# A change to a kernel

A Trainium2 kernel in Tile. Each change is traced through the code before it is run; then its result is given, and at the end why.

## The inputs

From the reference program:

~~~python
D_MODEL = 1024
BATCH = 1
SEQ = 2048
DEPTH = 1
N_MIXERS = 2
D_RNN = 1280
LRU_BLOCKS = 16
LRU_BLOCK_W = D_RNN // LRU_BLOCKS
CONV_W = 4
LRU_C = 8.0
N_HEADS = 16
N_KV_HEADS = 4
HEAD_DIM = 64
GROUP = N_HEADS // N_KV_HEADS
WINDOW = 128
ATT_BLOCK = WINDOW
Q_DIM = N_HEADS * HEAD_DIM
KV_DIM = N_KV_HEADS * HEAD_DIM
QKV_DIM = Q_DIM + 2 * KV_DIM
N_GROUPS = 4
EXPERTS_PER_GROUP = 8
N_EXPERTS = N_GROUPS * EXPERTS_PER_GROUP
TOP_K = 2
D_EXPERT = 512
MOE_BLOCK = 128
ALPHA = (2 * DEPTH) ** 0.25
BETA = (8 * DEPTH) ** -0.25
LN_EPS = 1e-5
N_REC_LAYERS = (DEPTH + N_MIXERS - 1) // N_MIXERS
N_ATT_LAYERS = DEPTH // N_MIXERS
kernel_name = 'hybrid_rglru_swa_sink_alibi_hmoe'
~~~

The reference program's inputs, by name, type and shape:

~~~text
x: float32 [1, 2048, 1024]
rec_w_in: float32 [1, 1024, 2560]
rec_conv_w: float32 [1, 4, 1280]
rec_conv_b: float32 [1, 1280]
rec_w_r: float32 [1, 16, 80, 80]
rec_b_r: float32 [1, 1280]
rec_w_i: float32 [1, 16, 80, 80]
rec_b_i: float32 [1, 1280]
rec_lambda: float32 [1, 1280]
rec_w_out: float32 [1, 1280, 1024]
att_w_qkv: float32 [0, 1024, 1536]
att_sinks: float32 [0, 16]
att_w_o: float32 [0, 1024, 1024]
moe_w_group: float32 [1, 1024, 4]
moe_b_group: float32 [1, 4]
moe_w_expert: float32 [1, 1024, 32]
moe_b_expert: float32 [1, 32]
moe_w1: float32 [1, 32, 1024, 512]
moe_w3: float32 [1, 32, 1024, 512]
moe_w2: float32 [1, 32, 512, 1024]
ln_g: float32 [1, 2, 1024]
ln_b: float32 [1, 2, 1024]
~~~

## The kernel

This version passes the check below. Parts that the changes do not touch are left out, as marked.

~~~python
from contextlib import ExitStack
import concourse.bass as bass
import concourse.tile as tile
from concourse import mybir
from concourse.masks import make_identity
F32 = mybir.dt.float32
F16 = mybir.dt.float16
I32 = mybir.dt.int32
U32 = mybir.dt.uint32
AF = mybir.ActivationFunctionType
OP = mybir.AluOpType
AX = mybir.AxisListType
PSUM = bass.MemoryType.PSUM
P = 128
S = 2048
D = 1024
KD = D // P
R = 1280
NT = R // P
TC = 512
CH = [(0, 512), (512, 512), (1024, 512), (1536, 256), (1792, 256)]
# ... lines 22 to 29 left out
NE = 32
NG = 4
EG = 8
F = 512
KF = F // P
NTOK = S // P
TE = S + P
RX = 1.0 / ALPHA
XQ = 4
LOGIT_PAD = -1e30
STATIC = 2
# ... lines 41 to 50 stand in the diff
NOV = 64
ON_POOL = range(1, 24, 3)
SPARE = (10, 11)
PASSES = ((0, 0), (0, 1), (1, 0))
def sides(j):
    lo = (P * j) // BW * BW
    hi = -(-(P * (j + 1)) // BW) * BW
    out = []
    if lo < P * j:
        out.append((j - 1, lo - P * (j - 1), P))
    if hi > P * (j + 1):
        out.append((j + 1, 0, hi - P * (j + 1)))
    return out
NSIDE = [sum(b - a for _, a, b in sides(j)) for j in range(NT)]
WIDE = [j for j in range(NT) if 3 * NSIDE[j] > P]
# ... lines 66 to 74 left out
class Buf:
    def __init__(b, tag):
        b.tag, b.left, b.taken, b.free = tag, 0, False, 0.0
class Plan:
    LAT = {"PE": 0.25, "ACT": 0.2, "DVE": 0.2, "SP": 1.0, "POOL": 1.0, "-": 0.0}
    PRE = {"SP": 0.65, "POOL": 1.6}
# ... lines 81 to 85 left out
    def __init__(s, slots):
        s.slots, s.ops, s.last, s.fence = slots, [], {}, 0.0
    def op(s, eng, us, emit, after=(), behind=(), dma=0.0, uses=(), want=1e9, table=None, kind=None, alt=None, fence=None):
        o = Plan.Op()
        o.eng, o.us, o.emit, o.dma, o.want, o.table = eng, us, emit, dma, want, table
        o.alt, o.fence = alt, fence
        o.after, o.behind, o.uses = list(after), list(behind), list(uses)
        if kind:
            if kind in s.last:
                o.behind.append(s.last[kind])
            s.last[kind] = o
        for b in o.uses:
            b.left += 1
        o.next, o.start, o.end, o.i = [], None, None, len(s.ops)
        for a in o.after + o.behind:
            a.next.append(o)
        s.ops.append(o)
        return o
    def ready(s, o, free):
        t = s.fence if o.fence == "r" else 0.0
        for a in o.behind:
            if a.start is None:
                return None
            t = max(t, a.start)
        for a in o.after:
            if a.end is None:
                return None
            t = max(t, a.end + (0.02 if a.eng == o.eng and not a.dma else s.LAT[a.eng]))
        n = {}
        for b in o.uses:
            if not b.taken:
                k = n[b.tag] = n.get(b.tag, -1) + 1
                f = free[b.tag][k] if k < len(free[b.tag]) else None
                if not isinstance(f, float):
# ... lines 120 to 122 left out
    def run(s):
        for o in reversed(s.ops):
            for n in o.next:
                w = n.want - o.us
                if o in n.after:
                    w -= s.LAT[o.eng] + (o.dma + s.PRE[o.eng] if o.dma else 0.0)
                o.want = min(o.want, w)
        wait = {e: sorted((o for o in s.ops if o.eng == e or o.alt and o.alt[0] == e), key=lambda o: (o.want, o.i)) for e in s.LAT}
        idle = dict.fromkeys(s.LAT, 0.0)
        free = {t: [0.0] * n for t, n in s.slots.items()}
        order, dma, table = [], 0.0, None
        while any(wait.values()):
            best = None
            for e in wait:
                top = None
                for o in wait[e][:80]:
# ... lines 139 to 141 left out
                    if t is None:
                        continue
                    t = max(t, idle[e])
                    if o.dma:
                        t = max(t, dma - s.AHEAD)
                    w = o.want
                    if o.table and not (table and table in o.table):
                        w += 3 * s.SWITCH
                    if top is None or (t, w) < top[:2] and not (w > top[1] + s.FAR and t + s.LONG * o.us > top[0]):
                        top = (t, w, o)
                if top and (best is None or top[0] < best[0]):
# ... lines 153 to 157 left out
            if e != o.eng:
                o.eng, o.us = o.alt
            o.start = t
            if o.table and not (table and table in o.table):
                table = o.table[0]
                t += s.SWITCH
            o.end = idle[o.eng] = t + o.us
            if o.dma:
                dma = o.end = max(dma, o.end + s.PRE[o.eng]) + o.dma
            if o.fence == "w":
                s.fence = max(s.fence, o.end + s.LAT[o.eng])
            for b in o.uses:
# ... lines 170 to 173 left out
                b.free = max(b.free, o.end + s.LAT[o.eng])
                if not b.left:
                    free[b.tag] = [b.free if x is b else x for x in free[b.tag]]
            order.append(o)
# ... lines 178 to 182 left out
def plan_setup(tc, io, k, cst):
    nc, plan = tc.nc, k.plan
# ... lines 185 to 189 left out
    k.before = t([P, P], F16, "before")
    k.earlier = t([NE, NE], F32, "earlier")
    k.ones = t([P, P], F16, "ones")
    k.rows = t([P, NTOK, 2, 4], I32, "rows")
# ... lines 194 to 199 left out
    k.pcol = t([P, 1], F32, "pcol")
# ... lines 201 to 205 left out
    k.due = t([P, NE], F32, "due")
# ... lines 207 to 214 left out
    def pool():
# ... lines 216 to 218 left out
        iota(k.iota32, [[1, NE]], 0, 0)
        iota(k.dif, [[1, P]], 0, -1)
        iota(k.pcol, [[1, 1]], 0, 1)
        iota(k.steps, [[P, NTOK]], 0, 0)
        for v, x in ((k.ones, 1.0), (k.rows, 0), (k.msum[:, 0], 0.0), (empty, 0), (empty[:, :, 1], 2 * S)):
            nc.gpsimd.memset(v, x)
        for j in range(2):
            for i in range(2):
                nc.gpsimd.iota(k.rows[:, :, j, i], pattern=[[P, NTOK]], base=0, channel_multiplier=1)
        for r in range(NE):
# ... lines 229 to 235 stand in the diff
            for g in range(P // w):
                nc.gpsimd.memset(k.part[w, n][g * w:(g + 1) * w], float(g))
    def derived():
        nc.gpsimd.tensor_copy(k.identh, k.ident)
        nc.gpsimd.tensor_scalar(k.before, k.dif, 0.0, None, op0=OP.is_gt)
        nc.gpsimd.tensor_scalar(k.earlier, k.dif[:NE, :NE], 0.0, None, op0=OP.is_lt)
        for b, i in ((k.bonus_row, k.iota32[:NE]), (k.bonus_col, k.pcol[:NE])):
            nc.gpsimd.tensor_scalar(b, i, -1.0, float(STATIC), op0=OP.mult, op1=OP.add)
            nc.gpsimd.tensor_scalar(b, b, 0.0, 2.0 * S, op0=OP.max, op1=OP.mult)
        for i, (w, n) in enumerate(kinds):
            if n < w:
                pc, sl = k.part[w, n], part[:, i, 2:3]
                for g in range(P // w):
                    rows = slice(g * w, (g + 1) * w)
                    nc.gpsimd.tensor_scalar(sl[rows], k.pcol[rows], float(g * w + n), 2.0 * S * P / w, op0=OP.is_ge,
                                            op1=OP.mult)
                nc.gpsimd.tensor_add(pc[:, 1:2], pc[:, 1:2], sl)
    def tables():
        tv = k.table.rearrange("(p a b) w -> p a (b w)", p=P, b=32)
        nc.sync.dma_start(tv, empty.rearrange("p b w -> p (b w)")[:, None, :].to_broadcast([P, tv.shape[1], P]))
    def router():
        nc.sync.dma_start(k.wrt, io["w_rt"])
        row = io["b_rt"]
        nc.sync.dma_start(k.brt, bass.AP(tensor=row.tensor, offset=row.offset, ap=[[0, P], [1, 40]]))
    a = plan.op("POOL", 12.0, pool, want=0.0)
    b = plan.op("POOL", 6.0, derived, [a], want=100.0)
    k.tables = plan.op("SP", 0.5, tables, [a], dma=4.0, want=120.0)
    k.router = plan.op("SP", 1.0, router, dma=0.5, want=110.0)
    k.set_up = [a, b]
EARLY = {"xraw": 2, "xt": 12, "wsp": 3, "xr": 1, "xc": 3, "xs": 3, "ge": 3, "nb": 2, "tg": 4, "ta": 2,
         "th": 2}
LATE = {"y": 10, "row": 4, "exs": 1, "rxT": 1, "route": 3}
CHOOSE = 2.5
PS1 = {"mm": 2, "ri": 2, "o": 2, "rt": 2}
class Recurrence:
    def __init__(s, tc, io, k, early, late, big, eps, lps):
        s.tc, s.nc, s.io, s.k, s.plan = tc, tc.nc, io, k, k.plan
# ... lines 273 to 283 left out
    def op(s, eng, us, emit, *a, late=False, big=False, kind=None, **kw):
        o = s.plan.op(eng, us, emit, *a, kind=kind or (eng, emit.__qualname__), **kw)
        if not late:
            s.early_ops.append(o)
        if big:
            s.big_ops.append(o)
        return o
    def vectors(s):
# ... lines 292 to 324 left out
        a = s.op("SP", 0.5, lambda: nc.sync.dma_start(vec, s.io["vec"]), dma=0.2)
        s.vec_ready = s.op("DVE", 0.5, scaled, [a])
        b = s.op("ACT", 0.4, exps, [a], table="e")
        b = s.op("DVE", 0.3, inverse, [b])
        s.decay_ready = s.op("POOL", 6.0, series, [b])
    def gate_weights(s):
# ... lines 331 to 335 left out
        for u0, u1 in ((0, 2), (2, 4), (4, NT)):
            sl, m = slice(u0, u1), u1 - u0
            for g, nm in ((0, "w_r"), (1, "w_i")):
                for side in (False, True):
                    raw, cell = Buf("row"), {}
# ... lines 341 to 345 left out
                    def lo(cell=cell, g=g, sl=sl, side=side, u0=u0, m=m):
                        raw = cell["raw"]
                        if not side:
                            nc.vector.scalar_tensor_tensor(wg[:, g, 1, sl], raw, WS, wg[:, g, 0, sl],
                                                           op0=OP.mult, op1=OP.subtract)
                            return
                        for i in range(m):
# ... lines 353 to 357 left out
                            nc.vector.scalar_tensor_tensor(o[p], raw[p, i], WS, wn[p, g, j],
                                                           op0=OP.mult, op1=OP.subtract)
                    a = s.op("SP", 0.5, load, dma=0.18 * m, uses=[raw])
# ... lines 361 to 364 left out
    def out_weights(s):
# ... lines 366 to 370 left out
        for j in range(NT):
            raw, cell = Buf("row"), {}
# ... lines 373 to 377 left out
            def lo(cell=cell, j=j):
                nc.vector.scalar_tensor_tensor(wo[:, 1, j], cell["raw"], WS, wo[:, 0, j], op0=OP.mult, op1=OP.subtract)
            a = s.op("SP", 0.5, load, dma=1.46, uses=[raw], late=True, kind="xrow")
# ... lines 381 to 383 left out
        def norms():
            for t, row in ((s.lng, s.io["ln_g"][0:1, :]), (s.lnb, s.io["ln_b"][0:1, :])):
                nc.sync.dma_start(t, bass.AP(tensor=row.tensor, offset=row.offset, ap=[[0, P], [1, D]]))
# ... lines 387 to 390 left out
        a = s.op("SP", 1.0, norms, dma=2.9, late=True)
        s.norm_ready = s.op("DVE", 1.2, scaled, [a], late=True)
    def load_x(s, c):
        nc = s.nc
        t0, n = CH[c]
        for d in range(KD):
            tag = "xraw" if c or d < 2 else "tg" if d < 6 else "ta"
            raw, xt, cell = Buf(tag), Buf("xt"), {}
# ... lines 399 to 410 left out
            a = s.op("SP", 0.5, load, dma=0.73 * n / TC, uses=[raw], kind="xraw")
            b = s.op("DVE" if c else "ACT", 0.4 * n / TC if c else act(n), hi, [a], uses=[raw, xt], kind="xhi")
            s.xt[c, d] = xt, [b, s.op("DVE", dve(n), lo, [b], uses=[raw, xt])]
    def load_w(s, c, j):
        nc = s.nc
        w, cell = Buf("wsp"), {}
# ... lines 417 to 422 left out
        def lo():
            t = s.tiles["w", c, j]
            nc.vector.scalar_tensor_tensor(t[:, 1], cell["raw"], WS, t[:, 0], op0=OP.mult, op1=OP.subtract)
# ... lines 426 to 430 left out
        if c:
            return w, [s.op("SP", 0.5, again, [s.kept[j]], dma=1.46, uses=[w], kind="whi")]
        raw = Buf("row")
        a = s.op("SP", 0.5, load, dma=1.46, uses=[raw], kind="wraw")
        b = s.op("ACT", act(D), hi, [a], uses=[raw, w], kind="whi")
        d = s.op("DVE", dve(D), lo, [b], uses=[raw, w])
        s.kept[j] = s.op("SP", 0.5, keep, [b, d], dma=1.46, uses=[w], kind="keep", want=s.at + 30.0)
        return w, [b, d]
    def group(s, c, q):
        n = TC // CH[c][1]
        return range(q * n, q * n + n)
    def halves(s, c, t, js):
        N = CH[c][1]
        return {j: t[..., i * N:(i + 1) * N] for i, j in enumerate(js)}
    def project(s, c, js, base, at):
        nc = s.nc
        p, us = Buf("mm"), 0.65 * CH[c][1] / TC
        for j in js:
# ... lines 449 to 451 left out
            for d0 in range(0, KD, n):
# ... lines 453 to 462 left out
                o = s.op("PE", us * n, mm, ws + [y for x in xs for y in x[1]], uses=[w, p] + [x[0] for x in xs],
                         want=at + us * d0, kind="proj")
# ... lines 465 to 467 left out
    def branch(s, c, js, at):
# ... lines 469 to 498 left out
        us = 2 * G * (0.08 + N / 787)
# ... lines 500 to 535 left out
    def gate(s, c, js, g, nb, nb_ops, at):
        nc, N = s.nc, CH[c][1]
        p, t, cell, out = Buf("ri"), Buf("tg"), {}, []
        for j, nb_op in zip(js, nb_ops):
# ... lines 540 to 557 left out
            us = (1.3 if j in WIDE else 0.87) * N / TC
# ... lines 559 to 561 left out
    def recur(s, c, js, at):
# ... lines 563 to 577 left out
        cut = lambda t: s.halves(c, t, js)
# ... lines 579 to 592 left out
        def root():
# ... lines 594 to 621 left out
        ys = [s.ys[sup, j] for j in js]
# ... lines 623 to 625 left out
    def out_tile(s, i, at):
# ... lines 627 to 629 left out
        row, st = Buf("row"), Buf("route")
# ... lines 631 to 652 left out
        def root():
# ... lines 654 to 657 left out
            nc.vector.scalar_tensor_tensor(z, z, cell["mv"][:, 0:1], s.lng, op0=OP.subtract, op1=OP.mult)
# ... lines 659 to 661 left out
            nc.vector.scalar_tensor_tensor(z, z, cell["sd"], s.lnb[:, h * 512:(h + 1) * 512], op0=OP.mult, op1=OP.add)
# ... lines 663 to 673 left out
        ys = [s.ys[c, j] for j in range(NT)]
# ... lines 675 to 693 left out
    def route(s, t, cell, x_ops, row, st, at):
# ... lines 695 to 750 left out
        def places():
# ... lines 752 to 756 left out
        def scatter(j):
            sc = nc.gpsimd.indirect_dma_start(
                out=k.table, out_offset=bass.IndirectOffsetOnAxis(ap=k.dest[:, t, j:j + 1], axis=0),
                in_=k.rows[:, t, j], in_offset=None, bounds_check=NE * TE - 1, oob_is_err=False)
            s.tc.declare_no_dep(sc.ins, group="scatter", reason="slots of different tokens differ")
            s.tc.add_to_no_dep_group("scatter", sc.ins)
        cs = []
        for h in range(2):
            p = Buf("rt")
            o = s.op("PE", 0.45, lambda h=h: transposes(h), [x_ops[h], *k.set_up], uses=[p, row, xT], want=at + 25.0,
                     kind="route", late=True)
            cs.append(s.op("ACT", 0.48, lambda h=h: copy(h), [o], uses=[p, xT], late=True, kind="rcopy"))
        before = []
        if t == FIRST:
            before = [s.room(k.chosen[-1], at + 20.0)]
        p = Buf("rt")
        o = s.op("PE", 1.64, logits, cs + [k.router], uses=[p, xT], want=at + 28.0, kind="route", late=True)
        c = s.op("DVE", CHOOSE, choose, [o, *before], uses=[p, st], late=True, kind="choose")
        k.chosen.append(c)
        m = s.op("DVE", 0.12, less, [c], uses=[st], late=True)
        e = s.op("ACT", 0.47, exps, [m], uses=[st], table="e", late=True)
        g = s.op("DVE", 0.66, gates, [e], uses=[st], late=True)
        p = Buf("rt")
        o = s.op("PE", 0.05, prefix, [c], uses=[p, st], want=at + 31.0, kind="route", late=True)
        d = s.op("DVE", 0.5, places, [o], uses=[p, st], late=True)
        for j in range(2):
            k.scattered.append(s.op("POOL", 1.05, lambda j=j: scatter(j), [d, g, k.tables], uses=[st], dma=0.1,
                                    want=at + 36.0, late=True, kind="scatter"))
    def room(s, last, at):
# ... lines 786 to 789 left out
        def fill():
            lack = s.l([1, STATIC], F32, "lack")
            nc.vector.tensor_scalar(lack, cell["n"], -1.0, float(P), op0=OP.mult, op1=OP.add)
            nc.vector.scalar_tensor_tensor(msum[:1, :STATIC], lack, 0.0, msum[:1, :STATIC], op0=OP.max, op1=OP.add)
        p = Buf("rt")
        o = s.op("PE", 0.1, count, [last], uses=[p], want=at, kind="route", late=True)
        return s.op("DVE", 0.15, fill, [o], uses=[p], late=True)
    def add(s, at):
        s.xt, s.xcs, s.ges, s.ys, s.kept, s.begun = {}, {}, {}, {}, {}, {}
# ... lines 799 to 802 left out
        for c, (t0, n) in enumerate(CH):
            f = n / TC
            s.load_x(c)
            groups = [s.group(c, q) for q in range(NT * n // TC)]
            us = [sum(2.6 if j in WIDE else 1.75 for j in js) * f for js in groups]
            for q, js in enumerate(groups):
# ... lines 809 to 812 left out
                if q:
                    s.recur(c, groups[q - 1], at)
                    at += us[q - 1]
# ... lines 816 to 819 left out
            at += us[-1]
# ... lines 821 to 824 left out
def plan_rank(s, k, at):
# ... lines 826 to 833 left out
    def rank():
        t = lambda shape, dtype, name: s.l(shape, dtype, name)
        row, col, gt, eq = t([NE, NE], F32, "rrow"), t([NE, 1], F32, "col"), t([NE, NE], F32, "gt"), t([NE, NE], F32, "eq")
# ... lines 837 to 839 left out
        nc.vector.tensor_scalar(gt, row, col, None, op0=OP.is_gt)
        nc.vector.scalar_tensor_tensor(eq, row, col, k.earlier, op0=OP.is_equal, op1=OP.mult)
        nc.vector.scalar_tensor_tensor(eq, gt, 1.0, eq, op0=OP.mult, op1=OP.add, accum_out=rk)
        nc.vector.tensor_scalar(k.R_, k.iota32[:NE], rk, None, op0=OP.is_equal)
        nc.vector.tensor_copy(k.vals[:, 0:1], k.pcol[:NE])
# ... lines 845 to 860 left out
    a, b, d = Buf("rt"), Buf("rt"), Buf("rt")
# ... lines 862 to 867 left out
class Completion:
    def __init__(s, k):
        s.k = k
        s.steps = [("DVE", 0.3, s.both), ("PE", 0.2, s.counts), ("DVE", 2.5, s.blocks), ("DVE", 1.2, s.overflow),
                   ("SP", 0.5, s.put_list), ("DVE", 1.2, s.experts), ("DVE", 1.2, s.turns), ("DVE", 2.1, s.last), ("DVE", 1.8, s.before),
                   ("DVE", 1.8, s.before2), ("PE", 0.6, s.count), ("DVE", 1.0, s.base), ("DVE", 1.4, s.place),
                   ("DVE", 1.4, s.tile), ("DVE", 1.0, s.row), ("DVE", 2.3, s.row2), ("PE", 1.0, s.token),
                   ("DVE", 1.0, s.check)]
    def take(s, sc):
        half, f = sc.bitcast(F16), 0
        def part(n, dtype=F32):
            nonlocal f
            v = sc[:, f:f + n] if dtype == F32 else half[:, 2 * f:2 * f + n]
# ... lines 881 to 884 left out
        s.B = part((NTOK + 1) * NE, F16).rearrange("p (t e) -> p t e", e=NE)
        s.ct, s.c, s.run, s.vi, s.one = part(2 * NTOK), part(NTOK), part(NE), part(2), part(NE)
        s.a, s.q, s.w = part(NTOK), part(NTOK), part(NTOK)
        s.I = part(NTOK * NTOK, F16).rearrange("p (t a) -> p t a", a=NTOK)
        f = 1536
        s.two = part(NOV * 2, F16)[:NE].rearrange("p (i n) -> p i n", i=2)
        s.over, s.nb, s.upto, s.scr, s.oh, s.ovone = (part(NE)[:NOV] for _ in range(6))
        s.ovs, s.lst = part(4)[:NOV], part(2)[:NOV].bitcast(I32)
        s.cmp = half[:NOV, :NE * NTOK].rearrange("p (e b) -> p e b", b=NTOK)
        s.pos = sc[:, :NTOK * NE].rearrange("p (t e) -> p t e", e=NE)
# ... lines 895 to 902 left out
    def blocks(s):
# ... lines 904 to 908 left out
        v.tensor_reduce(s.nb, s.cmp, axis=AX.X, op=OP.add)
        v.memset(s.ovone, 1.0)
        v.tensor_tensor_scan(s.upto, s.ovone, s.nb, 0.0, op0=OP.mult, op1=OP.add)
        v.tensor_scalar(s.scr, s.upto, s.k.pcol[:NOV], None, op0=OP.is_le)
        v.tensor_reduce(s.ovs[:, 0:1], s.scr, axis=AX.X, op=OP.add)
        v.tensor_scalar(s.oh, s.k.iota32[:NOV], s.ovs[:, 0:1], None, op0=OP.is_equal)
    def overflow(s):
        v = s.k.nc.vector
        v.tensor_sub(s.over, s.nb, s.upto)
        v.scalar_tensor_tensor(s.over, s.over, s.k.pcol[:NOV], s.ovone, op0=OP.add, op1=OP.mult)
        v.scalar_tensor_tensor(s.over, s.over, float(P), s.k.caps, op0=OP.mult, op1=OP.add)
        v.scalar_tensor_tensor(s.scr, s.over, 1.0, s.oh, op0=OP.mult, op1=OP.mult, accum_out=s.ovs[:, 1:2])
        v.scalar_tensor_tensor(s.scr, s.pb[:, 0], 1.0, s.oh, op0=OP.mult, op1=OP.mult, accum_out=s.ovs[:, 2:3])
        v.scalar_tensor_tensor(s.lst[:, 0:1], s.ovs[:, 2:3], float(TE), s.ovs[:, 1:2], op0=OP.mult, op1=OP.add)
        v.tensor_scalar(s.lst[:, 1:2], s.ovs[:, 2:3], float(NQ * P), None, op0=OP.mult)
# ... lines 924 to 933 left out
    def last(s):
        v = s.k.nc.vector
        v.tensor_reduce(s.ct, s.A, axis=AX.X, op=OP.add)
# ... lines 937 to 941 left out
    def before(s):
        v = s.k.nc.vector
        v.memset(s.B[:, 0], 0.0)
        v.memset(s.one, 1.0)
        for t in range(8):
            v.tensor_add(s.B[:, t + 1], s.B[:, t], s.C[:, t])
    def before2(s):
        for t in range(8, NTOK):
            s.k.nc.vector.tensor_add(s.B[:, t + 1], s.B[:, t], s.C[:, t])
    def count(s):
# ... lines 952 to 954 left out
        mm(s.pt[:, :NE], s.k.ones, s.B[:, NTOK], start=True, stop=True)
        mm(s.pp, s.k.before, flat(s.C), start=True, stop=False)
        mm(s.pp, s.k.ones, flat(s.B[:, :NTOK]), start=False, stop=True)
    def base(s):
        v = s.k.nc.vector
        v.tensor_tensor_scan(s.run, s.one, s.pt[:, :NE], 0.0, op0=OP.mult, op1=OP.add)
        v.tensor_sub(s.run, s.run, s.pt[:, :NE])
        v.tensor_tensor(s.pos, s.pp.rearrange("p (t e) -> p t e", e=NE),
                        s.run[:, None, :].to_broadcast([P, NTOK, NE]), op=OP.add)
    def place(s):
        s.k.nc.vector.tensor_mul(s.pos, s.pos, s.C)
        s.k.nc.vector.tensor_reduce(s.c, s.pos, axis=AX.X, op=OP.add)
    def tile(s):
        v = s.k.nc.vector
        shape = [P, NTOK, NTOK]
        v.tensor_tensor(s.I, s.c[:, :, None].to_broadcast(shape), s.k.steps[:, None, :].to_broadcast(shape), op=OP.is_ge)
        v.tensor_reduce(s.a, s.I, axis=AX.X, op=OP.add)
# ... lines 972 to 974 left out
    def row(s):
        v = s.k.nc.vector
        v.tensor_copy(s.w, s.k.rows[:, :, 0, 0])
        v.tensor_mul(s.I, s.I, s.w[:, :, None].to_broadcast([P, NTOK, NTOK]))
        v.scalar_tensor_tensor(s.q, s.a, float(-P), s.c, op0=OP.mult, op1=OP.add)
        v.tensor_scalar(s.q, s.q, s.k.pcol, None, op0=OP.subtract)
    def row2(s):
        shape = [P, NTOK, P]
        s.k.nc.vector.tensor_tensor(s.Q, s.q[:, :, None].to_broadcast(shape), s.k.dif[:, None, :].to_broadcast(shape),
                                    op=OP.is_equal)
    def token(s):
        s.pq = s.k.psum()[:, :NTOK]
        for t in range(NTOK):
            s.k.nc.tensor.matmul(s.pq, s.Q[:, t], s.I[:, t], start=(t == 0), stop=(t == NTOK - 1))
    def check(s):
        v = s.k.nc.vector
# ... lines 991 to 998 stand in the diff
        v.tensor_scalar(s.k.nover[:, 1:2], s.vi[:1, 0:1], 1.0, float(NTOK), op0=OP.min, op1=OP.mult)
        v.tensor_scalar(s.k.nover[:, 2:3], s.vi[:1, 0:1], 1.0, None, op0=OP.min)
MOE = {"idx": 24, "sidx": 22, "sxg32": 6, "sxg64": 4, "xT": 2, "hid": 2, "y01": 2,
       "hT": 2, "h": 4, "raw": RAWS, "w": RING, "reg": 6}
SMALL = {"siq": 22, "tst": 6, "tmv": 6, "tsd": 6}
NX = P + max(sum(w for _, w, _ in units(c)) for c in CAPS)
def moe(tc, io, k, base):
    nc, plan = tc.nc, k.plan
    idf = k.identh
    k.psum = lambda: k.psy.tile([P, 512], F32, name="o", bufs=PS1["o"])
    def psum_f16():
        return k.psy.tile([P, 4, P], F32, name="rt", bufs=PS1["rt"]).rearrange("p a b -> p (a b)").bitcast(F16)
    def rest(name):
        return k.rest.tile([P, KD, P], F32, name=name, bufs=LATE[name]).rearrange("p d c -> p (d c)")
# ... lines 1013 to 1031 left out
        return w
    def split_hi(w, raw, q, scale=WS):
        o = q * WQ % 2048
        nc.scalar.activation(w[:, 0, o:o + WQ], raw, AF.Copy, scale=scale)
    def split_lo(w, raw, q):
        o = q * WQ % 2048
        nc.vector.scalar_tensor_tensor(w[:, 1, o:o + WQ], raw, WS, w[:, 0, o:o + WQ], op0=OP.mult, op1=OP.subtract)
    def scatter(to, rows, y, last, group, **kw):
        sc = nc.gpsimd.indirect_dma_start(
            out=to, out_offset=bass.IndirectOffsetOnAxis(ap=rows, axis=0), in_=y, in_offset=None,
            bounds_check=last, oob_is_err=False, **kw)
# ... lines 1043 to 1051 stand in the diff
        def index(b, at):
            src = k.table[at(b.o, b.w), :]
            b.idx = tile_([P, 4], I32, "sidx")
            nc.sync.dma_start(b.idx, bass.AP(tensor=src.tensor, offset=src.offset,
                                             ap=[[0, b.g]] + [list(x) for x in src.ap]))
        def rows(b):
            b.gq = b.idx[:, 2:3].bitcast(F32)
            b.iq = tile_([P, 2], I32, "siq")
            nc.vector.scalar_tensor_tensor(b.iq, b.idx[:, 0:2], float(b.g), k.part[b.w, b.n],
                                           op0=OP.mult, op1=OP.add)
        def fetch(b):
            t = tile_([P, b.c], F32, f"sxg{b.w}")
            gather(t.bitcast(F16), k.xhl.rearrange("t (q c) -> (t q) c", q=b.g), b.iq[:, 0:1])
# ... lines 1065 to 1084 left out
        def y(b):
            b.yg = tile_([P, b.c], F32, f"sxg{b.w}")
            nc.scalar.activation(b.yg, b.py, AF.Copy, scale=b.gq)
        def put_y(b, t):
            scatter(k.acc.rearrange("t (q c) -> (t q) c", q=b.g), b.iq[:, 1:2], b.yg, S * b.g - 1, t,
                    compute_op=OP.add)
    class Expert:
        def __init__(b, cap, slot, static=False, place_x="row"):
            b.cap, b.n, b.slot, b.xT, b.W = cap, min(cap, P), slot, None, {}
            b.units = [Unit(o, w, n) for o, w, n in units(cap)]
            b.tokens = FIRST * P if static else S
# ... lines 1096 to 1100 left out
        def index(b, at):
            b.idx = k.rest.tile([P, 4], I32, name="idx", bufs=MOE["idx"])
            nc.sync.dma_start(b.idx[:b.n], k.table[at(0, b.n), :])
            b.gq = b.idx[:, 2:3].bitcast(F32)
        def fetch(b):
            t = rest(b.place_x)
            gather(t[:b.n].bitcast(F16), k.xhl[:b.tokens], b.idx[:b.n, 0:1])
# ... lines 1108 to 1113 left out
        def put_xT(b, a):
            if b.xT is None:
# ... lines 1116 to 1141 left out
        def down(b, h):
            py = b.py[h] = k.psum()[:b.n]
            for i in range(KF):
                for m, (a, q) in enumerate(PASSES):
                    o = (i % 2) * D + h * 512
                    nc.tensor.matmul(py, k.hT[b.slot][:, a, i, :b.n], b.W["w2", i // 2][:, q, o:o + 512],
                                     start=(i == 0 and m == 0), stop=(i == KF - 1 and m == 2))
        def y(b, h):
            if h == 0:
                b.yg = rest("row")
            nc.scalar.activation(b.yg[:b.n, h * 512:(h + 1) * 512], b.py[h], AF.Copy, scale=b.gq[:b.n])
# ... lines 1153 to 1159 stand in the diff
            nc.vector.scalar_tensor_tensor(z, b.py[h], b.gq[:b.n], z, op0=OP.mult, op1=OP.add)
            if h == 0:
                b.st = tile_([P, 2, 6], F32, "tst")[:b.n]
            nc.vector.bn_stats(b.st[:, h], z)
            if h == 1:
                b.mv = tile_([P, 2], F32, "tmv")[:b.n]
                nc.vector.bn_aggr(b.mv, b.st.rearrange("p a b -> p (a b)"))
# ... lines 1167 to 1179 stand in the diff
            pairs[i // 2] = tile_([P, 2, D], F32, "y01") if i < NTOK - 2 else split_tile().rearrange(
                "p a c -> p (a c)").bitcast(F32).rearrange("p (j c) -> p j c", j=2)
        return pairs[i // 2]
    class Tail:
        def __init__(b, i):
# ... lines 1185 to 1191 stand in the diff
                nc.vector.bn_stats(st[:, n], z[:, n * 512:(n + 1) * 512])
            b.mv = tile_([P, 2], F32, "tmv")
            nc.vector.bn_aggr(b.mv, st.rearrange("p a b -> p (a b)"))
        def root(b):
            b.sd = tile_([P, 1], F32, "tsd")
            nc.scalar.activation(b.sd, b.mv[:, 1:2], AF.Sqrt, bias=k.eps2)
        def sums(b):
            b.mv, b.sd = tile_([P, 2], F32, "tmv"), tile_([P, 1], F32, "tsd")
            nc.scalar.activation(b.z, b.z, AF.Identity, accum_out=b.mv[:, 1:2])
            nc.scalar.mul(b.mv[:, 0:1], b.mv[:, 1:2], 1.0 / D)
            nc.scalar.mul(b.sd, b.mv[:, 1:2], -1.0 / D)
        def squares(b):
            nc.scalar.activation(rest("row"), b.z, AF.Square, bias=b.sd, accum_out=b.mv[:, 1:2])
            nc.scalar.activation(b.sd, b.mv[:, 1:2], AF.Sqrt, bias=k.eps2, scale=1.0 / D)
        def norm(b):
            nc.vector.scalar_tensor_tensor(b.z, b.z, b.mv[:, 0:1], k.lng2, op0=OP.subtract, op1=OP.mult)
        def shift(b):
            nc.vector.reciprocal(b.sd, b.sd)
            nc.vector.scalar_tensor_tensor(b.z, b.z, b.sd, k.lnb2, op0=OP.mult, op1=OP.add)
        def store(b):
            scatter(k.out, k.tok_out[:, b.i:b.i + 1], b.z, S - 1, "out")
    B = [Expert(CAPS[ORDER[t]], t % MOE["hT"], t < STATIC, "row" if t < STATIC else ("exs", "rxT")[t % 2]) for t in range(NE)]
# ... lines 1214 to 1220 left out
    at, now = {}, base
    for what, t, i in seq:
        b = B[t]
        cols = b.cols[i]
        at[what, t, i] = now
        if what == "up":
            now += 4 * up_us(cols) + (1.0 if cols[0] == 0 else 0.0) + 0.4 * len(b.units) * (cols[1] > P)
        else:
            now += 5.2 * (cols[0] == 0) + sum(2.0 if u.w == 32 else 2.8 for u in b.units) * (cols[1] > P)
            at["end", t + 1] = now
    rows, raws, idx, buf, weight, scatters, reg, at_row = {}, {}, {}, {}, {}, {}, {}, {}
    def add(kind, *args, **kw):
        return plan.op(*args, kind=kind, **kw)
    def plan_index(t):
        b, r = B[t], ORDER[t]
        if r < STATIC:
            rows[t] = lambda q: slice((r * NQ + q) * P, (r * NQ + q + 1) * P)
# ... lines 1238 to 1240 left out
        else:
            def value():
                ev = nc.sync.value_load(k.er[0:1, 0, r:r + 1], min_val=0, max_val=NE - 1)
                rows[t] = lambda q: bass.ds(ev * (NQ * P) + q * P, P)
                at_row[t] = lambda o, n: bass.ds(ev * TE + o, n)
            reg[t] = Buf("reg")
            regs = [reg[t]]
            reg[t].op = add("reg", "SP", 0.5, value, [k.ranked], uses=regs)
        for v in [b] + b.units:
            buf[v, "idx"] = Buf("idx" if v is b else "sidx")
        us = [b] if r < STATIC else [b] + b.units
        for v in us:
            idx[v] = add("idx", "SP", 0.6, lambda v=v: v.index(at_row[t]),
                         k.scattered[:2 * FIRST] if r < STATIC else k.scattered,
                         behind=[x.op for x in regs] + [k.big_done] * (r >= STATIC), dma=0.1,
                         uses=regs + [buf[v, "idx"]])
        if r < STATIC:
            for v in b.units:
                idx[v] = add("idxB", "SP", 0.6, lambda v=v: v.index(at_row[t]), k.scattered, behind=[k.big_done],
                             dma=0.1, uses=[buf[v, "idx"]])
    def plan_fetch(t):
        b = B[t]
        xT = buf[b, "xT"] = Buf("xT")
        for i in range(2):
            buf[b, "copies", i] = []
        for v in [b] + b.units:
            part = len(b.cols) - 1 if v is not b else 0
            copies, sfx = buf[b, "copies", part], "B" * part
            xs = Buf(b.place_x if v is b else f"sxg{v.w}")
            g = idx[v] if v is b else add("rows" + sfx, "DVE", 0.15, v.rows, [idx[v]], uses=[buf[v, "idx"]])
            f = add("fetch" + sfx, "POOL", 1.05, v.fetch, [g] + (k.x1_ready if part or t >= STATIC else k.x1_ready[:FIRST]), dma=1.46 * (b.n if v is b else v.w) / P,
                    uses=[buf[v, "idx"], xs])
            for a in range(2 if v is b else 1):
                pt = Buf("rt")
                if v is b:
                    us, m, what, put = 0.45, 8 * b.n, lambda a=a: b.transpose(a), lambda a=a: b.put_xT(a)
                else:
                    us, m, what, put = 0.057 * v.c / 64, 2 * v.c, v.transpose, lambda v=v: v.put_xT(b.xT)
                p = add("x" + sfx, "PE", us, what, [f], behind=[k.big_done], uses=[xs, pt],
                        want=at["up", t, part] - 1.5)
                copies.append(add("xT" + sfx, "ACT", act(m), put, [p], uses=[pt, xT]))
    def plan_weight(t, n, h):
        key = (t, n, h)
        spare, i = len(weight) in SPARE, len(weight)
        w, done = Buf("y01" if spare else "w"), []
        regs = [reg[t]] if reg[t] else []
        for q in range(h * 2048 // WQ, (h + 1) * 2048 // WQ):
            raw = Buf("raw")
            def load(q=q):
                raws[t, n, q] = load_raw(n, q, rows[t])
            on_pool = i * 2048 // WQ + q % (2048 // WQ) in ON_POOL
            def hi(q=q, on_pool=on_pool):
                if q * WQ % 2048 == 0:
                    B[t].W[n, h] = split_tile(spare)
                split_hi(B[t].W[n, h], raws[t, n, q], q, 1.0 if on_pool else WS)
            def lo(q=q):
                split_lo(B[t].W[n, h], raws.pop((t, n, q)), q)
            r = add("raw", "SP", 0.5, load, behind=[k.early_done] + [x.op for x in regs], dma=2.91 * WQ / 2048,
# ... lines 1299 to 1301 left out
            def rest_(q=q):
                raw, w, o = raws.pop((t, n, q)), B[t].W[n, h], q * WQ % 2048
# ... lines 1304 to 1306 left out
            a = add("w_hi", "ACT", act(WQ), hi, [r], behind=[k.big_done] * spare, uses=[raw, w])
            e, us, f = ("POOL", 2.3, rest_) if on_pool else ("DVE", dve(WQ), lo)
            done += [a, plan.op(e, us, f, [a], uses=[raw, w])]
# ... lines 1310 to 1312 left out
    def plan_up(t, i):
        b = B[t]
        cols = b.cols[i]
        if i == 0:
            buf[b, "hT"] = Buf("hT")
        hT, hids, silus, us, m = buf[b, "hT"], [Buf("hid"), Buf("hid")], [], up_us(cols), 2 * (cols[1] - cols[0])
        ready = buf[b, "h", i] = []
        for q, n in enumerate(("w1", "w3")):
            ws, ops = parts(t, n)
            for h in range(2):
                ph, hid = Buf("h"), hids[h]
                want = at["up", t, i] + (2 * q + h) * us
                o = add("up" + "B" * i, "PE", us, lambda n=n, h=h: b.up(n, h, cols), ops + buf[b, "copies", i],
                        uses=ws + [buf[b, "xT"], ph], want=want)
                soon = want + us + 1.0
                if n == "w1":
                    silus.append(add("silu" + "B" * i, "ACT", act(m), lambda h=h: b.silu(h, cols), [o], uses=[ph, hid], want=soon,
                                     table="s"))
                else:
                    x = plan.op("DVE", dve(m), lambda h=h: b.hidden(h, cols), [o, silus[h]], uses=[ph, hid], want=soon)
                    x = add("h_hi" + "B" * i, "ACT", act(m), lambda h=h: b.h_hi(h, cols), [x, started], uses=[hid, hT])
                    ready += [x, plan.op("DVE", dve(m), lambda h=h: b.h_lo(h, cols), [x], uses=[hid, hT])]
    def plan_put(t, v, yg, y, want, behind=()):
        first = v is B[t] and t < STATIC
        rows = B[t].n if v is B[t] else v.w
        return plan.op("POOL", 1.05, lambda: v.put_y(f"y{t}"), y + k.acc_ready[:FIRST if first else NTOK], behind=behind,
                       dma=1.46 * rows / P, want=want, fence="w", uses=[yg, buf[v, "idx"]])
    def plan_down(t, i):
        b = B[t]
        ws, ops = parts(t, "w2")
        want, last = at["down", t, i], len(b.cols) - 1
        scatters.setdefault(t, [])
        if i == 0:
            yg, ys, downs, pys = Buf("row"), [], [], []
            for h in range(2):
                py = Buf("o")
                o = add("down" + "B" * i, "PE", 2.6, lambda h=h: b.down(h), ops + buf[b, "h", 0], uses=ws + [buf[b, "hT"], py],
                        want=want)
# ... lines 1351 to 1364 stand in the diff
            o = add("down" + "B" * i, "PE", us, lambda u=u: u.down(b), ops + buf[b, "h", i], uses=ws + [buf[b, "hT"], py],
                    want=want)
# ... lines 1367 to 1385 stand in the diff
        pb = [Buf("o")]
        o = plan.op("DVE", 0.01, lambda: c.take(tile_([P, 2, D], F32, "y01").rearrange("p j c -> p (j c)")), [k.turned],
                    behind=[k.big_done], uses=[sc])
        for i, (e, us, f) in enumerate(c.steps):
            us_ = [sc] + (pb if f in (c.counts, c.blocks, c.overflow) else py if f in (c.count, c.base) else
# ... lines 1391 to 1404 stand in the diff
            o = plan.op(e, us, f, [o, norms], uses=[y] + [Buf("row")] * (f == b.squares), want=end + TW,
                        table="q" if e == "ACT" else None)
        add("out", "POOL", 1.05, b.store, [o], uses=[y], dma=1.46, want=end + 25.0)
        return o
    for t in range(NE):
        plan_index(t)
        plan_fetch(t)
    for what, t, i in seq:
        if i == 0:
            for n in ("w1", "w3") if what == "up" else ("w2",):
                for h in range(2):
                    plan_weight(t, n, h)
    def start():
        k.hT = [once([P, 2, KF, NX], F16, f"hT{i}") for i in range(MOE["hT"])]
        k.eps2 = once([P, 1], F32, "eps2")
        k.nlast = once([1, 3], I32, "nlast")
        k.tok, k.tok_out = once([P, NTOK], I32, "tok"), once([P, NTOK], I32, "tok_out")
        nc.gpsimd.memset(k.eps2, EPS)
        for x in k.hT:
            nc.gpsimd.memset(x, 0.0)
    def load_norms():
        for t, row in ((k.lng2, io["ln_g"][1:2, :]), (k.lnb2, io["ln_b"][1:2, :])):
            nc.sync.dma_start(t, bass.AP(tensor=row.tensor, offset=row.offset, ap=[[0, P], [1, D]]))
    started = plan.op("POOL", 3.1, start, behind=[k.big_done], want=base)
    norms = plan.op("SP", 1.0, load_norms, k.x1_ready, behind=[started, k.early_done], dma=2.9, want=base + 100.0)
    for what, t, i in seq:
# ... lines 1431 to 1441 stand in the diff
            one = once([1, 2], I32, "oone")
            nc.sync.dma_start(one, k.olist[bass.ds(i, 1), :])
            place = nc.sync.value_load(one[0:1, 0:1], min_val=0, max_val=NE * TE - P)
            row = nc.sync.value_load(one[0:1, 1:2], min_val=0, max_val=(NE - 1) * NQ * P)
            b = Expert(P, 0)
            b.index(lambda o, n: bass.ds(place + o, n))
            b.fetch()
            for a in range(2):
                b.transpose(a)
                b.put_xT(a)
            for n in ("w1", "w3", "w2"):
                for q in range(4096 // WQ):
                    raw = load_raw(n, q, lambda q: bass.ds(row + q * P, P))
# ... lines 1455 to 1469 left out
            b.put_y(None)
        with tc.For_i(0, again, 1) as i:
            t = Tail(0)
            t.z = tile_([P, 2, D], F32, "y01")[:, 0]
            nc.sync.dma_start(t.z, k.acc[bass.ds(i * P, P), :])
            for f in (t.stats, t.root, t.norm, t.shift):
                f()
            nc.sync.dma_start(k.out[bass.ds(i * P, P), :], t.z)
def program(tc, io, out):
    k = K()
    k.out, k.nc = out, tc.nc
    plan = k.plan = Plan({**EARLY, **LATE, **PS1, **MOE})
    k.x1_ready, k.acc_ready, k.chosen, k.scattered = [], [], [], []
    with ExitStack() as cx:
        dr = cx.enter_context(tc.tile_pool(name="dram", bufs=1, space=bass.MemoryType.DRAM))
        k.acc = dr.tile([S, D], F32, name="acc")
        k.xhl = dr.tile([S, 2 * D], F16, name="xhl")
        k.wpre = dr.tile([2 * NT, P, 2 * D], F16, name="wpre")
        k.table = dr.tile([NE * TE, 4], I32, name="table")
# ... lines 1489 to 1491 left out
        keep = pool(cx, "keep")
        k.rest, k.psy = pool(cx, "rest", side="right"), pool(cx, "rest_ps", side="right", space=PSUM)
        early, big = ExitStack(), ExitStack()
        rec = Recurrence(tc, io, k, pool(early, "early"), k.rest, pool(big, "big", side="right"),
                         pool(early, "early_ps", space=PSUM), k.psy)
        plan_setup(tc, io, k, keep)
        end = rec.add(8.0)
        plan_rank(rec, k, end + 40.0)
# ... lines 1500 to 1507 left out
        k.early_done = plan.op("-", 0.0, weights_pools, behind=rec.early_ops)
        k.big_done = plan.op("-", 0.0, work_pools, behind=rec.big_ops + [k.early_done])
        k.lng2, k.lnb2 = rec.lng, rec.lnb
        moe(tc, io, k, end + 20.0)
def prepare(inp):
# ... lines 1513 to 1515 left out
    vec = np.stack([inp["rec_conv_w"][0][t] for t in range(4)]
                   + [inp["rec_conv_b"][0], inp["rec_b_r"][0], inp["rec_b_i"][0], inp["rec_lambda"][0]], axis=-1)
    w_in = inp["rec_w_in"][0].reshape(KD, P, 2 * NT, P).transpose(2, 1, 0, 3)
    def gate_tiles(w):
# ... lines 1520 to 1524 left out
        for j in range(NT):
            cols = slice(j * P, (j + 1) * P)
            own[:, j] = full[cols, cols]
            rows = np.concatenate([full[i * P + a:i * P + b, cols] for i, a, b in sides(j)])
            if j not in WIDE:
                rows = np.concatenate([rows] * 3)
            side[:len(rows), j] = rows
# ... lines 1532 to 1552 left out
def kernel(**inputs):
# ... lines 1554 to 1560 left out
    out = nc.dram_tensor("out", (S, D), F32, kind="ExternalOutput").ap()
# ... lines 1562 to 1564 left out
    return np.asarray(r.results[0]["out"]).reshape(1, S, D)
~~~

## The check

Each version is built for the chip and then run in the instruction-level simulator with its race detector on. The run must end, and the outputs must be finite and agree with the reference within bounds. A version can fail by a data race, a semaphore race, a deadlock, NaN or inf, wrong values, a read of memory that it has not written, or a refusal by the build. The simulator fills memory that was never written with NaN and refuses most reads of bytes that still belong to an earlier tile. Tile gives a tile its slot at its first write; tiles of one tag take their slots in the order in which the code first writes them, while other ready work may be reordered; a deadlock over slots is found when the kernel is built.

## Change 1, to the kernel above

~~~diff
--- before.py
+++ after.py
@@ -41,10 +41,11 @@
 FIRST = 12
 CAPS = [192, 192, 224, 192, 184, 176, 168, 164, 160, 160, 156, 152, 152, 148, 148, 144, 140, 140, 136, 136,
         128, 128, 128, 126, 124, 120, 120, 120, 120, 116, 112, 112]
-ORDER = [0, 1, 17, 16, 18, 15, 19, 14, 20, 13, 21, 12, 22, 11, 2, 23, 3, 24, 4, 25, 5, 26, 6, 27, 7, 28, 8, 29, 9, 30, 10, 31]
+ORDER = [0, 1, 17, 16, 18, 15, 19, 14, 20, 13, 21, 12, 22, 11, 2, 23, 3, 24, 4, 25, 5, 26, 6, 27, 7, 28, 8, 10, 29, 9, 30, 31]
 TW = 15.0
 BY_ACT = 12
-TAIL = [13, 16, 18, 19, 21, 22, 24, 25, 26, 28, 29, 30, 31, 31, 32, 32]
+TAIL = [13, 16, 18, 19, 21, 22, 24, 25, 26, 27, 28, 29, 30, 31, 31, 31]
+DIRECT, LATE_TILES = 2, 2
 WQ = 1024
 NQ = 4096 // WQ
 RING, RAWS = 10, 6
@@ -229,7 +230,7 @@
             nc.gpsimd.memset(k.trow[:, ORDER[r]:ORDER[r] + 1], float(r))
             if r == 0 or CAPS[r] != CAPS[r - 1]:
                 nc.gpsimd.memset(k.caps[:, r:], float(CAPS[r]))
-            due = [P * sum(x <= t + 1 for x in TAIL[:-1]) for t in (r - 1, r)]
+            due = [P * sum(x <= t + 1 for x in TAIL[:-LATE_TILES]) for t in (r - 1, r)]
             if r == 0 or due[0] != due[1]:
                 nc.gpsimd.memset(k.due[:, r:], float(due[1]))
         for w, n in kinds:
@@ -991,8 +992,9 @@
         v.tensor_copy(s.k.tok, s.pq)
         v.tensor_copy(s.k.tok_out, s.pq)
         m = s.vi[:, 1:2]
-        v.tensor_scalar(m, s.k.pcol, float(S - P), s.run[:, NE - 1:NE], op0=OP.add, op1=OP.is_ge)
-        v.scalar_tensor_tensor(s.k.tok_out[:, NTOK - 1:], m, 2.0 * S, s.pq[:, NTOK - 1:], op0=OP.mult, op1=OP.add)
+        for i in range(NTOK - LATE_TILES, NTOK):
+            v.tensor_scalar(m, s.k.pcol, float(P * i), s.run[:, NE - DIRECT:NE - DIRECT + 1], op0=OP.add, op1=OP.is_ge)
+            v.scalar_tensor_tensor(s.k.tok_out[:, i:i + 1], m, 2.0 * S, s.pq[:, i:i + 1], op0=OP.mult, op1=OP.add)
         v.tensor_tensor(s.run, s.run, s.k.due, op=OP.is_lt)
         v.tensor_reduce(s.vi[:, 0:1], s.run, axis=AX.X, op=OP.add)
         v.tensor_add(s.vi[:1, 0:1], s.vi[:1, 0:1], s.k.nover[:, 0:1])
@@ -1043,9 +1045,11 @@
         if group:
             tc.declare_no_dep(sc.ins, group=group, reason="slots have rows of their own")
             tc.add_to_no_dep_group(group, sc.ins)
+            if to is not k.out:
+                tc.declare_no_dep(sc.ins, group="tails", reason="nothing is added to a token that is complete")
     def gather(to, frm, rows):
-        nc.gpsimd.indirect_dma_start(out=to, out_offset=None, in_=frm,
-                                     in_offset=bass.IndirectOffsetOnAxis(ap=rows, axis=0))
+        return nc.gpsimd.indirect_dma_start(out=to, out_offset=None, in_=frm,
+                                            in_offset=bass.IndirectOffsetOnAxis(ap=rows, axis=0))
     class Unit:
         def __init__(b, o, w, n):
             b.o, b.w, b.n, b.g, b.c = o, w, n, P // w, D * w // P
@@ -1153,7 +1157,7 @@
         def put_y(b, t):
             scatter(k.acc[:b.tokens], b.idx[:b.n, 1:2], b.yg[:b.n], b.tokens - 1, t, compute_op=OP.add)
         def last_fetch(b):
-            b.z = rest("row")[:b.n]
+            b.z = b.o = rest("row")[:b.n]
             gather(b.z, k.acc, b.idx[:b.n, 0:1])
         def last_z(b, h):
             z = b.z[:, h * 512:(h + 1) * 512]
@@ -1167,13 +1171,16 @@
         def last_root(b):
             b.sd = tile_([P, 1], F32, "tsd")[:b.n]
             nc.scalar.activation(b.sd, b.mv[:, 1:2], AF.Sqrt, bias=k.eps2[:b.n])
+        def put_z(b, t):
+            scatter(k.acc, b.idx[:b.n, 1:2], b.z, S - 1, f"y{t}")
+            b.o = rest("row")[:b.n]
         def last_norm(b):
-            nc.vector.scalar_tensor_tensor(b.z, b.z, b.mv[:, 0:1], k.lng2[:b.n], op0=OP.subtract, op1=OP.mult)
+            nc.vector.scalar_tensor_tensor(b.o, b.z, b.mv[:, 0:1], k.lng2[:b.n], op0=OP.subtract, op1=OP.mult)
         def last_shift(b):
             nc.vector.reciprocal(b.sd, b.sd)
-            nc.vector.scalar_tensor_tensor(b.z, b.z, b.sd, k.lnb2[:b.n], op0=OP.mult, op1=OP.add)
+            nc.vector.scalar_tensor_tensor(b.o, b.o, b.sd, k.lnb2[:b.n], op0=OP.mult, op1=OP.add)
         def last_store(b):
-            scatter(k.out, b.idx[:b.n, 1:2], b.z, S - 1, "out")
+            scatter(k.out, b.idx[:b.n, 1:2], b.o, S - 1, None)
     pairs = {}
     def pair(i):
         if i // 2 not in pairs:
@@ -1185,7 +1192,7 @@
             b.i = i
         def fetch(b):
             b.z = pair(b.i)[:, b.i % 2]
-            gather(b.z, k.acc, k.tok[:, b.i:b.i + 1])
+            tc.add_to_no_dep_group("tails", gather(b.z, k.acc, k.tok[:, b.i:b.i + 1]).ins)
         def stats(b):
             z, st = b.z, tile_([P, 2, 6], F32, "tst")
             for n in range(2):
@@ -1351,14 +1358,12 @@
                 want += 2.6
                 downs.append(o)
                 pys.append(py)
-                if t < NE - 1:
+                if t < NE - DIRECT:
                     ys.append(add("y", "ACT", 0.6, lambda h=h: b.y(h), [o], uses=[py, yg, buf[b, "idx"]], want=want + 1.4))
-            if t < NE - 1:
+            if t < NE - DIRECT:
                 scatters[t].append(plan_put(t, b, yg, ys, want + 3.4))
             else:
-                zs = plan_last(downs, pys)
-                ys = [plan.op("ACT", 0.6, lambda h=h: b.y(h), [zs[h]], uses=[pys[h], yg], want=want + 12.0) for h in range(2)]
-                k.last_put = lambda after: plan_put(t, b, yg, ys, at["end", NE] + 30.0, after)
+                plan_direct(t, downs, pys, want)
         for u in b.units if i == last else ():
             py, yg = Buf("o"), Buf(f"sxg{u.w}")
             us = 2.0 if u.w == 32 else 2.8
@@ -1367,19 +1372,27 @@
             want += us
             y = plan.op("ACT", act(u.c), u.y, [o], uses=[py, yg, buf[u, "idx"]], want=want + 3.0)
             scatters[t].append(plan_put(t, u, yg, [y], want + 5.0))
-    def plan_last(downs, pys):
-        b = B[-1]
-        z, want, zs = Buf("row"), at["end", NE], []
-        o = plan.op("POOL", 1.05, b.last_fetch, [idx[b]] + [x for t in range(NE - 1) for x in scatters[t]],
-                    dma=1.46 * b.n / P, uses=[z], want=want - 5.0, fence="r")
+    def plan_direct(t, downs, pys, want):
+        b = B[t]
+        z = Buf("row")
+        o = plan.op("POOL", 1.05, b.last_fetch, [idx[b]] + [x for i in range(t) for x in scatters[i]],
+                    dma=1.46 * b.n / P, uses=[z, buf[b, "idx"]], want=want - 5.0, fence="r")
         for h in range(2):
-            o = plan.op("DVE", 1.45, lambda h=h: b.last_z(h), [o, downs[h]], uses=[z, pys[h]], want=want + h)
-            zs.append(o)
-        for e, us, f in (("ACT", 0.2, b.last_root), ("DVE", 1.2, b.last_norm), ("DVE", 1.3, b.last_shift)):
-            o = plan.op(e, us, f, [o, norms], uses=[z], want=want + 3.0, table="q" if e == "ACT" else None)
+            o = plan.op("DVE", 1.45, lambda h=h: b.last_z(h), [o, downs[h]], uses=[z, pys[h], buf[b, "idx"]], want=want + h)
+        out = z
+        if t < NE - 1:
+            out = Buf("row")
+            scatters[t].append(plan.op("POOL", 1.05, lambda: b.put_z(t), [o], dma=1.46 * b.n / P, want=want + 3.0,
+                                       fence="w", uses=[z, out, buf[b, "idx"]]))
+        root = plan.op("ACT", 0.2, b.last_root, [o], want=want + 3.0, table="q")
+        o = plan.op("DVE", 1.2, b.last_norm, [o, norms], behind=scatters[t], uses=[z, out], want=want + 3.0)
+        o = plan.op("DVE", 1.3, b.last_shift, [o, root], uses=[out], want=want + 3.0)
         k.last = o
-        plan.op("POOL", 1.05, b.last_store, [o], uses=[z], dma=1.46 * b.n / P, want=want + 5.0)
-        return zs
+        if t == NE - 1:
+            yg = Buf("row")
+            for h in range(2):
+                plan.op("ACT", 0.6, lambda h=h: b.y(h), [downs[h]], behind=[root], uses=[pys[h], yg], want=want + 30.0)
+        plan.op("POOL", 1.05, b.last_store, [o], uses=[out, buf[b, "idx"]], dma=1.46 * b.n / P, want=want + 5.0)
     def plan_completion():
         c = Completion(k)
         sc, py, pq = Buf("y01"), [Buf("o"), Buf("o")], [Buf("o")]
@@ -1391,14 +1404,13 @@
                          pq if f in (c.token, c.check) else [])
             o = plan.op(e, us, f, [o], uses=us_, want=at["end", 5] + 8.0 * i)
         return o
-    k.fetched, places = [], {}
+    places = {}
     def plan_tail(i, complete):
         b, r = Tail(i), TAIL[i]
         y = places.setdefault(i // 2, Buf("y01" if i < NTOK - 2 else "w"))
         end = at["end", min(r, NE)]
         o = add("tail", "POOL", 1.05, b.fetch, [complete] + [x for t in range(min(r - 1, NE)) for x in scatters[t]],
                 dma=1.46, uses=[y], want=end, fence="r")
-        k.fetched.append(o)
         stats = [("DVE", 1.35, b.stats), ("ACT", 0.2, b.root)] if i < BY_ACT else [
             ("ACT", 1.4, b.sums), ("ACT", 1.4, b.squares)]
         for e, us, f in (*stats, ("DVE", 1.2, b.norm), ("DVE", 1.3, b.shift)):
@@ -1431,11 +1443,11 @@
         (plan_up if what == "up" else plan_down)(t, i)
     complete = plan_completion()
     ends = [plan_tail(i, complete) for i in range(NTOK)]
-    k.last_put(k.fetched)
     plan.op("DVE", 0.1, lambda: nc.vector.tensor_copy(k.nlast, k.nover), ends + [k.last])
     with tc.manual_schedule():
         plan.run()
     with tc.For_i(0, nc.values_load(k.nlast[:, 2:3], min_val=0, max_val=1), 1):
+        B[-1].put_y(None)
         n = nc.values_load(k.nlast[:, 0:1], min_val=0, max_val=64)
         again = nc.values_load(k.nlast[:, 1:2], min_val=0, max_val=NTOK)
         with tc.For_i(0, n, 1) as i:
~~~

### Trace

1. The hunks in order.
- Constants: turns 27 to 31 of `ORDER` become 10, 29, 9, 30, 31. `TAIL` ends 27, 28, 29, 30, 31, 31, 31. `DIRECT` and `LATE_TILES` are both 2.
- `due`: counts over `TAIL[:-2]`; touches `k.due`.
- `check`: masks `tok_out` columns 14 and 15 against `s.run[:, 30:31]`.
- `scatter`: scatters with a group and a target other than `k.out` declare no dependence on group "tails". `gather` returns its instruction.
- `last_fetch`, `put_z`, `last_norm`, `last_shift`, `last_store`: new name `b.o` (tag "row"), a plain scatter of `b.z` into `k.acc`, and an output store with group `None`.
- `Tail.fetch`: each gather from `k.acc` joins "tails".
- `plan_down`, `plan_direct`: turns 30 and 31 take the direct path; tags "row", "o", "idx".
- `plan_tail`, end of `moe`: `k.fetched` and `k.last_put` go, and `B[-1].put_y(None)` moves into the conditional loop.

2. Shapes of the direct turns. Turn 30 has `ORDER[30] = 30` and turn 31 has rank 31. Both have `CAPS` 112, so `b.n = 112`, and a cap below 128 leaves nothing for units. `scatters[30]` therefore holds only `put_z`, and `scatters[31]` stays empty. `ORDER` is still a permutation: 10, 29, 9, 30, 31 replaces 29, 9, 30, 10, 31. All new slices are `[:112]`, starting at partition 0, and the DVE operands of `last_norm` (`b.o`, `b.z`, `k.lng2`) lie in SBUF, which is legal.

3. `due` and the mask. `k.due[:, r]` is 128 times the number of entries of `TAIL[:14]` that are at most r + 1. At r = 0 it is 0, at r = 12 it is 128, at r = 26 ten entries qualify (1280), and at r = 30 and 31 all fourteen do (1792). `s.run` is the exclusive prefix, the count of tokens whose last turn is below r. Tile i with `TAIL[i] = r + 1` waits for the scatters of turns 0 to r − 1, so it needs `run[r] >= 128(i+1)`, which matches the table. A shortfall feeds `s.vi[:, 0:1]` and triggers the recompute loop. Tiles 14 and 15 have r = 31 and wait for `scatters[0..29]`; sorted positions at or above `run[30]` get `2.0 * S` added and are dropped by the bounds check. Those tokens end at turn 30 or 31 and are stored by `last_store`. Tile 13 also has r = 31 but is unmasked, and `due[30] = 1792` guards it. The value logic is consistent while the check holds.

4. Values on the direct path. Turn 30 gathers `k.acc` into z, adds `py * gq` in `last_z`, writes z back with `put_z`, and normalises into a fresh "row" tile `b.o`. Is z overwritten while the scatter reads it? `last_norm` now writes `b.o` and only reads `b.z`, so both are readers. `b.o` is rebound inside `put_z`, and `behind=scatters[t]` emits `last_norm` after it. Turn 31 waits on `scatters[i]` for i < 31, including `put_z`; its gather is not in "tails", so Tile keeps that dependence. A token in both turns is stored twice into `k.out`, and group `None` leaves those two stores with a tracked write-after-write in emission order. `k.last` is overwritten by turn 31, the later one.

5. PSUM tag "o", two slots. Turn 30 releases `pys[h]` after `last_z(h)`; turn 31 then takes both and holds them through `last_z` and the ACT `b.y(h)`. The `b.y` ops are emitted behind `root`, which follows both `last_z` calls. Two reads of one bank by ACT and DVE are serialised by Tile's bank tracking within a tensor. The completion's "o" tiles are wanted from turn 5 on and are gone long before turn 30. No cycle forms here.

6. The moved `put_y(None)`. It reads `b.yg` and `b.idx` of turn 31. `b.yg` is written by `b.y(0)` and `b.y(1)` before the loop. It is a "row" tile with 4 slots, and that first instruction in the loop now reads it. Live at the end are z of turn 31, `yg`, turn 30's `b.o`, and the scratch tile of `squares` for tiles 12 to 15. The plan's `Buf` frees `yg` early, but before the loop at most the scratch tiles follow it and they can cycle through the other three slots. The "idx" tag has 24 slots with no later allocation before the loop. With group `None` the scatter keeps every dependence.

7. What the new declarations remove. Before the change, every tail gather from `k.acc` and every accumulate scatter into it were ordered by Tile, read after write and write after read, because here each tail gather is passed the whole of `k.acc`. The removed `k.last_put(k.fetched)` placed the last scatter behind all fetches. Now `put_y(f"y{t}")` and `put_z` both run `tc.declare_no_dep(sc.ins, group="tails", ...)`, and each tail gather is added to "tails". `plan.op` dependences only fix emission order; the printed `Plan` emits no semaphore. A gather emitted after a scatter only joins the group, so its own wait on earlier scatters may survive. A scatter emitted after a gather has declared that dependence away. The exact semantics of the call are not printed; the usage in `route.scatter` shows the same declare-then-add pattern.

8. Are the rows really disjoint for every tail? Tile 0 (r = 13) gathers 128 tokens complete after turn 11; scatters of turns 12 onward touch other tokens, provided `run[12] >= 128`. If the data misses any `due` entry, rows overlap there. The same holds through tile 13. For tiles 14 and 15 the claim fails by construction. The mask is applied only to `tok_out`: `v.tensor_copy(s.k.tok, s.pq)` is unmasked, and `Tail.fetch` gathers with `k.tok[:, b.i:b.i + 1]`. Tile 15 reads sorted positions 1920 to 2047, which hold the tokens that complete last, those of turns 30 and 31. `put_z` writes the `k.acc` rows of all tokens in turn 30's slots, including those whose last turn is 30, at positions `run[30]` to `run[31] − 1`. Since `due[30]` requires `run[30] >= 1792`, these positions fall in tiles 14 and 15.

9. Order of those accesses. Of the scatters, fetches 13, 14 and 15 wait on `scatters[0..29]` only. `last_fetch` of turn 30 waits on the same scatters, and `put_z` further needs two `last_z` ops of 1.45 µs each after the down matmuls. The fetches become ready earlier, if their "y01" and "w" slots are free, and so are likely emitted first on the POOL queue. `put_z` then carries no wait on them. The Trainium skill, "DMA: Bandwidth & Descriptors", states that two DMAs through the same queue are not ordered, that a DMA spreads over up to 16 engines with nothing ordering them, and that only the completion semaphore gives order. An indirect chain is absent: `put_z` waits on `last_z`, which waits on its own gather and matmuls, not on a tail gather's completion. `fence="w"` and `fence="r"` only shift planned start times. The gather's read and the scatter's write of the same `k.acc` rows are unordered.

10. Weighing. The values read from those rows are discarded by the `tok_out` mask, so wrong output is not expected from step 8, and `k.acc` rows are all written earlier, so no NaN arises. The slot pressure in step 6 is only a possible fault. The unordered read and write on `k.acc` rows depends on the emission order, which the plan makes likely, and any miss of `due` adds further overlaps. If the plan emits `put_z` before fetches 14 and 15, their own waits could close it and the version would pass. The forecast is a data race in DRAM on `k.acc`.

Verdict before the run: it fails with a data race (chance of passing: 36 in 100).

### Result

The version failed with a data race.

~~~text
RaceCondition: Single-core race (core 0)
WRITE(acc_57) without proper synchronization with prior op READ(acc_57) that updates DMASW5_49 to 336, but this WRITE only waited on DMASW5_49 >= 320. Both are SDMA packets (numbered per (queue, engine) ring, over the whole run, in the order their producers registered them): prior is packet #165 on SWDGE queue 0 (qPoolDynamic) engine 8; current is packet #168 on SWDGE queue 0 (qPoolDynamic) engine 0: different SDMA engines of one queue, and nothing but a waited semaphore orders packets across engines. Remedy: wait the earlier DMA's semaphore before issuing the later one, or keep every packet o [cut]
Prior Instruction I-20437 :  PL DMACopy wait:S[DMASW5_49]>=320 out=[dt.float32@w_20434_set:[[2048, 128], [1, 1024]]] in=[dt.float32@acc_57_set:[[1024, 2048], [1, 1024]], dt.int32@tok_7937_set+14:[[16, 128], [1, 1]], R[Pool_last_index_20435]] queue=qPoolDynamic mode=Copy oob_is_err=True cce_op=AluOpType.bypass single_packet=False ant_dge_precooked=False  update:S[DMASW5_49]+=16
Current Instruction I-20575 :  PL DMACopy wait:S[DVE_49]>=2013 out=[dt.float32@acc_57_set:[[1024, 2048], [1, 1024]]] in=[dt.float32@row_20374_set:[[1024, 112], [1, 1024]], dt.int32@idx_18349_set+1:[[4, 112], [1, 1]], R[Pool_val_2047_20573]] queue=qPoolDynamic mode=Copy oob_is_err=False cce_op=AluOpType.bypass single_packet=False ant_dge_precooked=False  update:S[DMASW0_49]+=16
~~~

## Trying a fix

Step 9 found it: I-20435's neighbour I-20437 is tile 14's gather (`tok` + 14), raising DMASW5_49 to 336; I-20575 is the 112-row `put_z`, waiting only on DVE_49. The message's end is cut. Turn 30's write must keep its dependence on tail gathers, so it needs group `None`.

~~~diff
--- before.py
+++ after.py
@@ -1173,5 +1173,5 @@
             nc.scalar.activation(b.sd, b.mv[:, 1:2], AF.Sqrt, bias=k.eps2[:b.n])
         def put_z(b, t):
-            scatter(k.acc, b.idx[:b.n, 1:2], b.z, S - 1, f"y{t}")
+            scatter(k.acc, b.idx[:b.n, 1:2], b.z, S - 1, None)
             b.o = rest("row")[:b.n]
         def last_norm(b):
~~~

With `None`, `put_z` declares nothing away, so Tile makes it wait for gathers already issued, and gathers issued later still wait for it. The accumulate scatters of turns 0 to 29 precede the fetches of tiles 14 and 15 and keep their declaration. No slot or tile changes, and the waits point to earlier Pool work, so no deadlock is expected. A later race, such as one between output stores, could still be hidden. Chance of passing: 80 in 100.

The patched version passed the check.

The run confirms that `put_z` needed Tile's wait; the patched version was not run on a chip. The patch cures the fault and keeps the direct turns. It gives up overlap of `put_z` with tail gathers issued before it, those of disjoint rows included. "I-20435's neighbour" is wrong: 20435 appears in the register name `Pool_last_index_20435`. After a miss of `due`, a `put_y` with its "tails" declaration can still race a gather.

## Why change 1 failed

The Trainium skill, "DMA: Bandwidth & Descriptors", gives the rule: DMAs on one queue are unordered across engines, and only the completion semaphore orders them. Before the change, Tile's tracked dependence on `k.acc` supplied that wait. The new declaration against group "tails" took that wait from `put_z`, although `put_z` writes rows that the gathers of tiles 14 and 15 can read.

On a chip the two DMAs could overlap, since nothing orders them. By the code, rows of tokens ending at turn 30 or 31 are dropped by `tok_out` and the bounds check, so the output is likely unharmed (not run).

The trace in hindsight. Steps 7 to 9 decided it. Recounted, `due` is 0, 128, 1280 and 1792 at r = 0, 12, 26 and 30. Step 7 rested on unprinted semantics of `declare_no_dep`, step 2 on the unprinted `units`, and step 9 guessed the emission order; the message confirms the dropped wait, the 112 rows and the order. The "row" slot pressure of step 6 stands in the patched version too and caused no failure there. The race did not need a miss of `due`. Step 9's reading that two DMAs through the same queue are not ordered is too broad: within one ring a later packet's write comes after an earlier packet's read. The reported packets are on engines 8 and 0, where nothing but a waited semaphore orders them.

To carry over. When a change declares indirect gathers and scatters on one DRAM tensor independent, check the index tile each DMA actually uses: a mask applied to the store indices (`tok_out`) does not remove rows from the gather indices (`tok`), and sharing a queue does not order a gather's reads before a later scatter's writes when their packets are on different engines; that takes a waited semaphore.
